# A change to a kernel

A Trainium2 kernel in raw Bass. Each change is traced through the code before it is run; then its result is given, and at the end why.

## The inputs

From the reference program:

~~~python
D_MODEL = 1024
BATCH = 1
SEQ = 512
DEPTH = 1
LRU_HEADS = 8
LRU_BLOCK = D_MODEL // 8
D_LRU = LRU_HEADS * LRU_BLOCK
CONV_GROUPS = 4
D_CONV = CONV_GROUPS * (D_MODEL // 8)
D_MIX = D_LRU + D_CONV
D_IN = 2 * D_LRU + 3 * D_CONV
IN_SPLITS = (D_LRU, 2 * D_LRU, 2 * D_LRU + D_CONV, 2 * D_LRU + 2 * D_CONV)
LRU_CONV_W = 4
LRU_PADS = ((LRU_CONV_W - 1, 0), (0, LRU_CONV_W - 1))
LRU_C = 8.0
SHORT_CONV_W = 3
PEER_HEADS = 8
PEER_QDIM = 256
PEER_HALF = PEER_QDIM // 2
N_KEYS = 128
N_EXPERTS = N_KEYS * N_KEYS
PEER_TOPK = 16
PEER_CHUNK = 128
LN_EPS = 1e-5
RMS_EPS = 1e-6
ALPHA = (2.0 * DEPTH) ** 0.25
BETA = (8.0 * DEPTH) ** -0.25
kernel_name = "hymba_griffin_shortconv_peer_encoder_block"
_drawn_inputs = setup_inputs
def setup_inputs(seed: int = 0) -> dict:
    key = jax.random.key(seed)
    ks = jax.random.split(key, 28)
    f32 = jnp.float32
    L = DEPTH
    def nrm(k, shape, scale):
        return jax.random.normal(k, shape, f32) * scale
    a0 = jax.random.uniform(ks[10], (L, 2, D_LRU), f32, minval=0.9, maxval=0.999)
    p = a0 ** (1.0 / LRU_C)
    lam = jnp.log(p) - jnp.log1p(-p)
    return {
        "x": nrm(ks[0], (BATCH, SEQ, D_MODEL), 1.0),
        "ln_emb_g": 1.0 + nrm(ks[1], (D_MODEL,), 0.02),
        "ln_emb_b": nrm(ks[2], (D_MODEL,), 0.02),
        "w_in": nrm(ks[3], (L, D_MODEL, D_IN), D_MODEL ** -0.5),
        "lru_conv_w": nrm(ks[4], (L, 2, LRU_CONV_W, D_LRU), LRU_CONV_W ** -0.5),
        "lru_conv_b": nrm(ks[5], (L, 2, D_LRU), 0.01),
        "lru_wa": nrm(ks[6], (L, 2, LRU_HEADS, LRU_BLOCK, LRU_BLOCK), LRU_BLOCK ** -0.5),
        "lru_ba": nrm(ks[7], (L, 2, D_LRU), 0.01),
        "lru_wx": nrm(ks[8], (L, 2, LRU_HEADS, LRU_BLOCK, LRU_BLOCK), LRU_BLOCK ** -0.5),
        "lru_bx": nrm(ks[9], (L, 2, D_LRU), 0.01),
        "lru_lambda": lam,
        "conv_w": nrm(ks[11], (L, SHORT_CONV_W, D_CONV), SHORT_CONV_W ** -0.5),
        "norm_lru_g": 1.0 + nrm(ks[12], (L, D_LRU), 0.02),
        "norm_conv_g": 1.0 + nrm(ks[13], (L, D_CONV), 0.02),
        "w_out": nrm(ks[14], (L, D_MIX, D_MODEL), BETA * D_MIX ** -0.5),
        "ln1_g": 1.0 + nrm(ks[15], (L, D_MODEL), 0.02),
        "ln1_b": nrm(ks[16], (L, D_MODEL), 0.02),
        "peer_wq": nrm(ks[17], (L, D_MODEL, PEER_HEADS * PEER_QDIM), D_MODEL ** -0.5),
        "peer_k1": nrm(ks[18], (L, N_KEYS, PEER_HALF), PEER_HALF ** -0.5),
        "peer_k2": nrm(ks[19], (L, N_KEYS, PEER_HALF), PEER_HALF ** -0.5),
        "peer_u": nrm(ks[20], (L, N_EXPERTS, D_MODEL), D_MODEL ** -0.5),
        "peer_v": nrm(ks[21], (L, N_EXPERTS, D_MODEL), BETA),
        "ln2_g": 1.0 + nrm(ks[22], (L, D_MODEL), 0.02),
        "ln2_b": nrm(ks[23], (L, D_MODEL), 0.02),
    }
def setup_inputs(seed=0):
    import zlib
    import numpy as np
    out = dict(_drawn_inputs(seed))
    spreads = {}
    factors = {'lru_ba': 20.279, 'lru_bx': 6.741, 'norm_conv_g': 2.694, 'ln2_g': 7.967, 'ln2_b': 8.217}
    for name, (base, spread) in spreads.items():
        noise = np.random.default_rng([zlib.crc32(name.encode()), seed]).standard_normal(out[name].shape)
        drawn = base * np.exp(spread * noise) if base else spread * noise
        out[name] = __import__('jax').numpy.asarray(drawn.astype(out[name].dtype))
    for name, factor in factors.items():
        out[name] = (out[name] * factor).astype(out[name].dtype)
    return out
~~~

## The kernel

This version passes the check below. Parts that the changes do not touch are left out, as marked.

~~~python
from contextlib import ExitStack
from dataclasses import dataclass
from typing import Callable
import numpy as np
import concourse.bass as bass
from concourse import mybir
F32 = mybir.dt.float32
F32R = mybir.dt.float32r
BF16 = mybir.dt.bfloat16
U32 = mybir.dt.uint32
I32 = mybir.dt.int32
ALU = mybir.AluOpType
ACT = mybir.ActivationFunctionType
AX = mybir.AxisListType
P = 128
T, D = 512, 1024
TB, KD = T // P, D // P
HALF_D = D // 2
HEADS = 8
CONV = 4
MIX = HEADS + CONV
LRU_W, SHORT_W = 4, 3
LRU_C = 8.0
QH, TOPK = 8, 16
WIDE = NARROW = 4
CANDS = WIDE * TOPK + (TOPK - WIDE) * NARROW
KEYS = 128
SLOTS = QH * TOPK
# ... lines 29 to 31 left out
DT = TB - 1
DTOK = DT * P
QC = 2 * QH
QUERIES_LAST = 3
BY_QUERIES = QC + QUERIES_LAST
MADE = 96
# ... lines 38 to 64 stand in the diff
PC_SHORT, PC_GAIN, PC_EMB_G, PC_EMB_B, PC_LN1_G, PC_LN1_B, PC_END = 0, 12, 24, 32, 40, 48, 56
COL_X, COL_GATE, COL_CB, COL_CC, COL_CX = 0, HEADS, 2 * HEADS, 2 * HEADS + CONV, 2 * HEADS + 2 * CONV
class Chain:
    def __init__(self, eng, sem):
        self.eng, self.sem, self.n = eng, sem, 0
# ... lines 70 to 73 left out
def after(eng, sem, count):
    if not isinstance(count, int) or count > 0:
        eng.wait_ge(sem, count)
def build(nc, a, out, gates_dram, act_dram):
    ctx = ExitStack()
    with ctx:
        sem = lambda name: ctx.enter_context(nc.semaphore(name))
        sb = lambda name, shape, dt=F32: ctx.enter_context(nc.sbuf_tensor(name, shape, dt))
        bank = [ctx.enter_context(nc.psum_tensor(f"bank{i}", [P, 512], F32)) for i in range(8)]
        h = sb("h", [P, TB, D])
        ident = sb("ident", [P, P])
        iota = sb("iota", [P, KEYS])
# ... lines 86 to 97 stand in the diff
        shared = feed_room.rearrange("p (i t) -> p i t", t=P)
        feed = ExpertFeed(a, sem, feed_room, act_dram, gates_dram)
        with ExitStack() as rs:
            rb = lambda name, shape, dt=F32: rs.enter_context(nc.sbuf_tensor(name, shape, dt))
# ... lines 102 to 115 stand in the diff
                        mixed.sync(eng)
                        asked.sync(eng)
                        made.sync(eng)
# ... lines 119 to 144 left out
class Programs:
# ... lines 146 to 150 left out
    released: Callable | None = None
# ... lines 152 to 214 stand in the diff
        self.gain, self.shift, self.whole, self.hi, self.lo = gain, shift, whole, hi, lo
        self.turned, self.whole_ready, self.hi_ready, self.ready = (sem(f"{name}_{n}") for n in (
            "turned", "whole_ready", "hi_ready", "split"))
    def turn(self, eng, tb, k):
        ins = self.nc.tensor.transpose(self.bank[k][:, tb * P:(tb + 1) * P], self.h[:, tb, k * P:(k + 1) * P],
                                       self.ident[:, :])
        if tb == TB - 1:
            ins.then_inc(self.turned, 1)
    def shape(self, eng, k):
        eng.wait_ge(self.turned, k + 1)
        after(eng, self.ready, k - 1)
        self.nc.scalar.activation(self.whole[:, k % 2, :], self.bank[k][:, :], ACT.Identity,
                                  scale=self.gain[:, k:k + 1], bias=self.shift[:, k:k + 1]).then_inc(self.whole_ready, 1)
# ... lines 228 to 233 left out
def in_one_place(nc, sb, name, shape):
# ... lines 235 to 241 stand in the diff
    hT_hi, hT_lo = acts.xhi, acts.xlo
# ... lines 243 to 275 left out
    turner = ByChannel(nc, sem, "hT", h, bank, ident, pB[:, PC_EMB_G:PC_EMB_G + KD],
# ... lines 277 to 282 left out
    consts_ready, sp_ready, exp_lam = (sem(n) for n in ("consts_ready", "softplus_ready", "exp_lambda"))
# ... lines 284 to 298 left out
    order = []
# ... lines 300 to 316 left out
    made = list(range(HEADS, MIX)) + list(range(HEADS))
    LOWER_BY_DVE = HX + 5
    out_bank = lambda tb, i, half: bank[(4, 0)[i] + 2 * (tb % 2) + half]
    def sync(eng):
        for tb in range(TB):
            eng.dma_start(h[:, tb, :], a["x"][0, tb * P:(tb + 1) * P, :]).then_inc(x_loaded[tb], 16)
        for n, c in enumerate(order):
            after(eng, w_lo_ready, n - NW + 1)
            eng.dma_start(acts.raw[n % NW][:, :], a["w_in_chunks"][c]).then_inc(w_loaded[n % NW], 16)
# ... lines 326 to 335 stand in the diff
        link = Chain(eng, pool_chain)
        G.memset(ones[:, :], 1.0)
        link(G.memset(ident[:, :], 0.0))
        link(G.affine_select(out=ident[:, :], in_=ident[:, :], compare_op=ALU.not_equal, fill=1.0,
# ... lines 340 to 347 stand in the diff
        eng.wait_ge(consts_ready, 1)
# ... lines 349 to 358 left out
        def head_output(g):
            eng.wait_ge(scan_ready, g + 1)
            eng.wait_ge(w_lo_ready, min(LOWER_BY_DVE + 2 * g + 2, len(order)))
            link(G.tensor_tensor(out=hd[:, 0, :], in0=hd[:, 0, :], in1=hd[:, 1, :], op=ALU.add))
            eng.wait_ge(z_used_act, n_act(HX + 2 * g + 1))
            G.tensor_tensor(out=y[:, g, :], in0=y[:, g, :], in1=hd[:, 0, :], op=ALU.mult).then_inc(y_ready, 1)
# ... lines 365 to 367 left out
            G.tensor_tensor(out=sq[:, int(g == 0), :], in0=y[:, g, :], in1=y[:, g, :], op=ALU.mult).then_inc(sq_ready, 1)
            if g:
                eng.wait_ge(sq_ready, i + 1)
                G.tensor_tensor(out=sq[:, 1, :], in0=sq[:, 1, :], in1=sq[:, 0, :], op=ALU.add).then_inc(total_ready, 1)
                eng.wait_ge(total_ready, g + 1)
        def conv_squares():
# ... lines 374 to 377 left out
            G.tensor_tensor(out=sq[:, 0, :], in0=sq[:, 0, :], in1=sq[:, 1, :], op=ALU.add).then_inc(total_ready, 1)
            eng.wait_ge(total_ready, 1)
        for tb in range(TB):
            invert_root(tb)
        G.memset(prods[:, :], 0.0).then_inc(prods_zero, 1)
# ... lines 383 to 385 left out
        for n in range(2, HX):
            w_lower(n)
            if n // 2 <= TB:
# ... lines 389 to 391 left out
                else:
                    G.tensor_tensor(out=blk, in0=blk, in1=ln[:, 1, :], op=ALU.add).then_inc(h_ready, 1)
# ... lines 394 to 404 left out
    def scalar(eng):
        eng.dma_start(pB[:, :], a["row_params"]).then_inc(p_loaded, 16)
# ... lines 407 to 413 left out
        link = Chain(eng, act_chain)
# ... lines 415 to 482 left out
        link = Chain(eng, dve_chain)
# ... lines 484 to 491 left out
        for tb in range(TB):
# ... lines 493 to 509 left out
        V.tensor_scalar(out=ln[:, :, :], in0=ln[:, :, :], scalar1=ALPHA, scalar2=None,
                        op0=ALU.mult).then_inc(ln_ready, 1)
        eng.wait_ge(p_loaded, 32)
        neg, mag, e, s, s2, poly = (t16[:, i, :] for i in range(6))
        V.tensor_scalar(out=hb[:, :], in0=pA[:, PC_BA:PC_BA + 32], scalar1=0.5, scalar2=None, op0=ALU.mult)
        link(V.tensor_scalar(out=neg, in0=pA[:, PC_LAM:PC_LAM + 16], scalar1=-1.0, scalar2=None, op0=ALU.mult))
        V.tensor_tensor(out=mag, in0=neg, in1=pA[:, PC_LAM:PC_LAM + 16], op=ALU.max).then_inc(exp_lam, 1)
# ... lines 517 to 629 left out
        for tb in range(TB):
# ... lines 631 to 645 left out
    def tensor(eng):
        mm = nc.tensor.matmul
        eng.wait_ge(consts_ready, 1)
        for tb in range(TB):
# ... lines 650 to 679 left out
        def sum_squares(i):
            eng.wait_ge(total_ready, (HEADS, 1)[i])
            for tb in range(TB):
                at = i * TB + tb
# ... lines 684 to 703 left out
        def in_parts(tb, i, c, halves, first, last):
            if tb == 1:
                at = made.index(c) + 1
# ... lines 707 to 732 left out
        for tb in range(1, TB):
# ... lines 734 to 758 left out
        G.tensor_tensor(out=rs[:, tb, :], in0=mv[:, tb, 1:2], in1=small[:, 2:3], op=ALU.add).then_inc(closing_chain, 1)
        eng.wait_ge(closing_chain, tb + 1)
        G.tensor_tensor(out=rs[:, tb, :], in0=rs[:, tb, :], in1=small[:, 0:1], op=ALU.pow).then_inc(rstd_ready, 1)
    return Programs(sync, tensor, scalar, vector, gpsimd, heads_done, normalised, out_used, inverted)
class ActPipeline:
    UB = 3
    def __init__(self, nc, a, sem, sb, bank, xhi, xlo):
        self.nc, self.bank, self.xhi, self.xlo = nc, bank, xhi, xlo
        self.turned_rows = a["peer_u_turned"]
        shared = [in_one_place(nc, sb, f"u_raw{i}", [P, D]) for i in range(self.UB)]
        self.raw, self.raw_parts = ([pair[i] for pair in shared] for i in range(2))
        self.hi = [sb(f"ut_hi{i}", [P, KD, P], F32R) for i in range(2)]
        self.lo = [sb(f"ut_lo{i}", [P, KD, P], F32R) for i in range(2)]
        self.loaded = [sem(f"u_loaded{i}") for i in range(self.UB)]
        self.hi_ready, self.lo_ready = sem("ut_hi_ready"), sem("ut_lo_ready")
        self.done, self.ready = sem("act_done"), sem("gelu_ready")
        self.stored = [sem(f"act_stored{i}") for i in range(GELS // 2)]
# ... lines 776 to 791 left out
    def product(self, eng, m, r, b=2):
# ... lines 793 to 805 left out
    def gelu(self, eng, m, r, b=2):
# ... lines 807 to 812 left out
    def lower(self, eng, m, r):
        eng.wait_ge(self.hi_ready, m + 1)
        self.nc.gpsimd.tensor_tensor(out=self.lo[r % 2][:, :, :], in0=self.by_channel(r),
                                     in1=self.hi[r % 2][:, :, :].bitcast(F32), op=ALU.subtract).then_inc(self.lo_ready, 1)
    def lower_by_vector(self, eng, m, r):
        eng.wait_ge(self.hi_ready, m + 1)
        self.nc.vector.tensor_tensor(out=self.lo[r % 2][:, :, :], in0=self.by_channel(r),
                                     in1=self.hi[r % 2][:, :, :].bitcast(F32), op=ALU.subtract).then_inc(self.lo_ready, 1)
class Selection:
    def __init__(self, nc, sem, sb, name, heads, iota, top, pos, key):
        self.nc, self.iota, self.top, self.pos, self.key = nc, iota, top, pos, key
        self.place = sb(f"place_{name}", [P, 2, heads, TOPK], U32)
        self.placef = sb(f"placef_{name}", [P, 2, heads * TOPK], BF16)
        self.keyf = sb(f"keyf_{name}", [P, heads, 2, TOPK], BF16)
        self.iotab = sb(f"iotab_{name}", [P, TOPK], BF16)
        self.hit = sb(f"hit_{name}", [P, heads, TOPK, TOPK], BF16)
        self.sel = sb(f"sel_{name}", [P, 3, heads * TOPK])
        self.ex = sb(f"ex_{name}", [P, heads, TOPK])
        self.total = sb(f"total_{name}", [P, heads])
        self.less_max, self.exp_ready = sem(f"less_max_{name}"), sem(f"exp_ready_{name}")
    def constants(self, link):
        link(self.nc.vector.tensor_copy(self.iotab[:, :], self.iota[:, 0:TOPK]))
    def places(self, link, tb, q, n):
        V, heads = self.nc.vector, slice(q, q + n)
        V.tensor_tensor(out=self.ex[:, 0:n, :], in0=self.top[:, tb, heads, :],
                        in1=self.top[:, tb, heads, 0:1].broadcast_to([P, n, TOPK]),
                        op=ALU.subtract).then_inc(self.less_max, 1)
        chosen, size = self.pos[:, tb, heads, :], n * TOPK
        by_row, by_narrow = (self.place[:, i, 0:n, :] for i in range(2))
        V.tensor_scalar(out=by_row, in0=chosen, scalar1=4, scalar2=None, op0=ALU.logical_shift_right)
        link(V.tensor_scalar(out=by_narrow, in0=chosen, scalar1=2, scalar2=None, op0=ALU.logical_shift_right))
        link(V.tensor_copy(self.keyf[:, 0:n, :, :], self.key[:, tb, heads, :, :]))
        row, col = (self.placef[:, i, 0:size].rearrange("p (q k) -> p q k", k=TOPK) for i in range(2))
        link(V.scalar_tensor_tensor(out=row, in0=by_narrow, scalar=float(WIDE * (NARROW - 1)), in1=by_row,
                                    op0=ALU.subtract, op1=ALU.max))
        wide, narrow = by_row.bitcast(F32), by_narrow.bitcast(F32)
        V.scalar_tensor_tensor(out=wide, in0=row, scalar=-float(TOPK), in1=chosen, op0=ALU.mult, op1=ALU.add)
        link(V.scalar_tensor_tensor(out=narrow, in0=row, scalar=-float(NARROW), in1=chosen, op0=ALU.mult, op1=ALU.add))
        link(V.scalar_tensor_tensor(out=col, in0=narrow, scalar=float(WIDE * (TOPK - NARROW)), in1=wide,
                                    op0=ALU.subtract, op1=ALU.max))
    def match(self, link, side, n):
        V, shape = self.nc.vector, [P, n * TOPK, TOPK]
        link(V.tensor_tensor(out=self.hit[:, 0:n, :, :].rearrange("p q k j -> p (q k) j"),
                             in0=self.placef[:, side, 0:n * TOPK].unsqueeze(2).broadcast_to(shape),
                             in1=self.iotab[:, :].unsqueeze(1).broadcast_to(shape), op=ALU.is_equal))
# ... lines 858 to 860 left out
    def weigh(self, link, side, n):
        hit = self.hit[:, 0:n, :, :]
        link(self.nc.vector.tensor_tensor(
            out=hit, in0=hit, in1=self.keyf[:, 0:n, side, :].unsqueeze(2).broadcast_to([P, n, TOPK, TOPK]), op=ALU.mult))
# ... lines 865 to 867 left out
    def softmax(self, eng, link, count, n, dst):
        V = self.nc.vector
        eng.wait_ge(self.exp_ready, count)
        link(V.tensor_reduce(self.total[:, 0:n], self.ex[:, 0:n, :], AX.X, ALU.add))
# ... lines 872 to 880 stand in the diff
        self.nc.scalar.activation(self.ex[:, 0:n, :], self.ex[:, 0:n, :], ACT.Exp).then_inc(self.exp_ready, 1)
class GatherPath:
    def __init__(self, nc, a, sem, sb, x):
        self.nc, self.x = nc, x
        self.table = a["peer_rows"]
        self.tile = [sb(f"gathered{i}", [P, 2 * D]) for i in range(RING)]
        self.rows = sb("expert_rows", [P, SLOTS], I32)
        self.gate = sb("expert_gates", [P, SLOTS])
        self.act = sb("expert_acts", [P, SLOTS])
        self.gel = sb("expert_gelus", [P, SLOTS])
        self.sum = sb("gather_sum", [P, D])
        self.listed = sem("rows_listed")
        self.loaded = [sem(f"tile_gathered{i}") for i in range(RING)]
        self.dotted, self.gelu_ready, self.weighed, self.added = (sem(n) for n in (
            "gather_dotted", "gather_gelu", "gather_weighed", "gather_added"))
    @staticmethod
    def products(ops):
        return (ops + 1) // 2
    @staticmethod
    def sums(ops):
        return ops // 2
# ... lines 902 to 909 stand in the diff
                                          ).then_inc(self.loaded[q % RING], 16)
    def use(self, eng, i):
        if i % 2:
            self.add(eng, i // 2)
        else:
            self.dot(eng, i // 2)
    def dot(self, eng, q):
        half = self.tile[q % RING][:, 0:D]
# ... lines 918 to 920 left out
    def weigh(self, eng, q):
        eng.wait_ge(self.dotted, q + 1)
        self.nc.scalar.activation(self.gel[:, q:q + 1], self.act[:, q:q + 1], ACT.Gelu).then_inc(self.gelu_ready, 1)
        eng.wait_ge(self.gelu_ready, q + 1)
        self.nc.scalar.activation(self.gel[:, q:q + 1], self.gel[:, q:q + 1], ACT.Copy,
                                  scale=self.gate[:, q:q + 1]).then_inc(self.weighed, 1)
    def add(self, eng, q):
        V, half, weight = self.nc.vector, self.tile[q % RING][:, D:2 * D], self.gel[:, q:q + 1]
# ... lines 929 to 936 left out
class ExpertFeed:
    SLOT = 4
    GATE_ROWS = 56
    G_PAIRS = 4
    def __init__(self, a, sem, shared, act_dram, gates_dram):
        self.v_rows, self.act_dram = a["peer_rows"][:, D:2 * D], act_dram
        self.g_rows = gates_dram.rearrange("c j b a t -> c j (b a t)")
        at = 0
        def part(columns):
            nonlocal at
            at += columns
            return shared[:, at - columns:at]
        self.v_raw = [part(D) for _ in range(self.SLOT)]
        self.g_in = [part(2 * DTOK) for _ in range(self.G_PAIRS)]
        assert at <= self.GATE_ROWS * P
        self.v_loaded = [sem(f"v_loaded{i}") for i in range(self.SLOT)]
        self.g_loaded = [sem(f"g_loaded{i}") for i in range(self.G_PAIRS)]
        self.a_loaded = [sem(f"a_loaded{i}") for i in range(2)]
# ... lines 955 to 973 left out
    def load_a(self, eng, c):
        eng.dma_start(self.a_in[c % 2][:, :], self.act_dram[c]).then_inc(self.a_loaded[c % 2], 16)
# ... lines 976 to 985 left out
    def load_first(self, eng, i):
# ... lines 987 to 992 left out
        elif i == self.SLOT + 1:
# ... lines 994 to 1000 stand in the diff
    sb = lambda name, shape, dt=F32: st.enter_context(nc.sbuf_tensor(name, shape, dt))
# ... lines 1002 to 1009 left out
    rep = sb("rep", [P, TB, KEYS])
    best = sb("best", [P, 2, TB, TOPK])
    cand = sb("cand", [P, TB, CANDS])
# ... lines 1013 to 1018 stand in the diff
    wq_loaded = [sem(f"wq_loaded{i}") for i in range(NW)]
# ... lines 1020 to 1046 left out
    def scalar(eng):
        def wq_upper(n):
            eng.wait_ge(wq_loaded[n % NW], 16 * (n // NW + 1))
            after(eng, q_done, n - 1)
            S.activation(wq_hi[n % 2][:, :, :], wq[n % NW][:, :, :], ACT.Copy).then_inc(wq_hi_ready, 1)
# ... lines 1052 to 1058 left out
        S.activation(keysT[:, :, :], bank[6][:, 0:2 * P].rearrange("p (s k) -> p s k", s=2),
                     ACT.Copy).then_inc(kt_ready, 1)
        for n in range(QC):
            eng.wait_ge(q_done, n + 1)
            after(eng, s_done, n - 1)
            S.activation(qT[:, n % 2, :], bank[4 + n % 2][:, :], ACT.Copy).then_inc(qT_ready, 1)
            if n + 2 < QC:
                wq_upper(n + 2)
# ... lines 1067 to 1075 stand in the diff
        def wq_lower(n):
            eng.wait_ge(wq_hi_ready, n + 1)
            G.tensor_tensor(out=wq_lo[n % 2][:, :, :], in0=wq[n % NW][:, :, :],
                            in1=wq_hi[n % 2][:, :, :].bitcast(F32), op=ALU.subtract).then_inc(wq_lo_ready, 1)
        for tb in range(TB):
# ... lines 1081 to 1083 left out
        for n in range(QC):
# ... lines 1085 to 1090 left out
                eng.wait_ge(turner.turned, KD)
            if 0 < n <= TB:
# ... lines 1093 to 1105 stand in the diff
        held_longer = (2, 3, 6, 7)
        mixed.out_used(eng, DT - 1)
        for tb in range(DT):
# ... lines 1109 to 1112 left out
        for tb in range(DT):
# ... lines 1114 to 1127 left out
        for n in range(QC):
# ... lines 1129 to 1139 left out
            if n == 0:
                eng.wait_ge(keys_loaded, 32)
                tr(bank[6][:, 0:P], keys[:, 0, :], ident[:, :])
                tr(bank[6][:, P:2 * P], keys[:, 1, :], ident[:, :]).then_inc(kt_done, 1)
# ... lines 1144 to 1147 left out
    def vector(eng):
        link = Chain(eng, chain)
# ... lines 1150 to 1152 left out
        def top16(src, spare, vals, places):
# ... lines 1154 to 1163 left out
            for tb in range(TB):
                ins = V.max_index(places(tb)[:, 8:16], vals(tb)[:, 8:16], spare(tb))
# ... lines 1166 to 1171 stand in the diff
            if side == 1:
                eng.wait_ge(s_used, n + 1)
                for rows, cols, at in ((slice(0, WIDE), slice(0, TOPK), slice(0, WIDE * TOPK)),
                                       (slice(WIDE, TOPK), slice(0, NARROW), slice(WIDE * TOPK, CANDS))):
                    shape = [P, TB, rows.stop - rows.start, cols.stop]
                    ins = V.tensor_tensor(out=cand[:, :, at].rearrange("p t (a b) -> p t a b", b=cols.stop),
                                          in0=best[:, 0, :, rows].unsqueeze(3).broadcast_to(shape),
                                          in1=best[:, 1, :, cols].unsqueeze(2).broadcast_to(shape), op=ALU.add)
                link(ins)
# ... lines 1181 to 1196 stand in the diff
        eng.wait_ge(qT_ready, QC)
# ... lines 1198 to 1219 stand in the diff
            "p c (h a t) -> p c h a t", h=2, a=2)
# ... lines 1221 to 1234 stand in the diff
            picks.constants(link)
            def select(tb, part):
                q, n = heads_of(tb)
                if part == 0:
                    picks.places(link, tb, q, n)
                elif part in (1, 4):
                    picks.match(link, part // 4, n)
                elif part in (2, 5):
# ... lines 1243 to 1256 stand in the diff
                b, t, u = n // GROUPS, n % GROUPS * NT, n % 2
                eng.wait_ge(selT_ready, b + 1)
                after(eng, g_done, n - 1)
                shape = [P, 2, NT, KEYS]
                V.tensor_tensor(out=hot[:, u, :, :, :],
# ... lines 1262 to 1275 stand in the diff
                            select(tb, part)
                for i in range(FAR_BY[m], FAR_BY[m + 1]):
                    far.use(eng, i)
# ... lines 1279 to 1290 stand in the diff
                    eng.wait_ge(g_copied, (b + 1) * HALF_GROUPS)
                high = int(part >= LOW_PARTS)
                rows, parts, first, nth_part = ((KEYS - LOW, HIGH_PARTS, LOW, part - LOW_PARTS) if high else
                                                (LOW, LOW_PARTS, 0, part))
                size = rows // 2 // parts
                kept, at = nth_part * size, first // 2 + nth_part * size
                eng.dma_start(gates_dram[at:at + size, :, b, :, :].rearrange("c j a t -> j c (a t)"),
                              stage[high][:, kept:kept + size, b % 2, :, :].rearrange("p c a t -> p c (a t)")
                              ).then_inc(g_stored[b % 2][high], 16)
            for m in range(BY_QUERIES, MADE):
                s = m - BY_QUERIES
# ... lines 1302 to 1314 stand in the diff
                acts.gelu_to_store(eng, m, m, m // GELS)
                for n in groups_in(s):
                    b, t, u, half = n // GROUPS, n % GROUPS * NT, n % 2, n // HALF_GROUPS % 2
                    if n % HALF_GROUPS == 0:
                        after(eng, g_stored[half][0], 16 * LOW_PARTS * b)
                        after(eng, g_stored[half][1], 16 * HIGH_PARTS * b)
                    eng.wait_ge(g_done, n + 1)
# ... lines 1322 to 1328 stand in the diff
                if s in TURN_AT:
                    b = TURN_AT[s]
                    eng.wait_ge(selT_done, b + 1)
                    S.activation(selT[:, b, :, :], bank[6][:, 0:3 * P].rearrange("p (a t) -> p a t", a=3),
                                 ACT.Copy).then_inc(selT_ready, 1)
        def tensor(eng):
            for m in range(BY_QUERIES, MADE):
                s = m - BY_QUERIES
                acts.product(eng, m, m)
                for n in groups_in(s):
                    u = n % 2
                    eng.wait_ge(hot_scaled, n + 1)
# ... lines 1341 to 1345 left out
                if s in TURN_AT:
# ... lines 1347 to 1351 left out
                    ins.then_inc(selT_done, 1)
        def sync(eng):
            for m in range(BY_QUERIES, MADE):
                s = m - BY_QUERIES
                acts.load_ahead(eng, m, m)
                acts.store(eng, m, m, act_dram)
# ... lines 1358 to 1379 stand in the diff
    STEPS = KEYS
    CLOSE = STEPS - SLOT
# ... lines 1382 to 1391 left out
    sb = lambda name, shape, dt=F32: st.enter_context(nc.sbuf_tensor(name, shape, dt))
# ... lines 1393 to 1415 left out
    def sync(eng):
        for i in range(GELS // 2):
            eng.wait_ge(acts.stored[i], 16 * (MADE // GELS))
# ... lines 1419 to 1432 left out
        for at, tb in enumerate(LAST):
            for half in range(2):
                cols = slice(half * HALF_D, (half + 1) * HALF_D)
                eng.wait_ge(out_ready, 2 * at + half + 1)
# ... lines 1437 to 1479 left out
    def scalar(eng):
        def v_upper(n):
            r = n % SLOT
            eng.wait_ge(v_loaded[r], 16 * (n // SLOT + 1))
            if n >= SLOT:
                eng.wait_ge(y_done, n - SLOT + 1)
            S.activation(v_hi[r][:, :], v_raw[r][:, :], ACT.Copy).then_inc(v_hi_ready, 1)
        def w_upper(n):
            eng.wait_ge(w_made, n + 1)
            S.activation(w_hi[n % SLOT][:, :], w32[:, n % 2, :], ACT.Copy).then_inc(w_hi_ready, 1)
# ... lines 1490 to 1492 left out
        for n in range(STEPS):
# ... lines 1494 to 1503 left out
            if is_live(n):
                if n < 2 * GELS:
                    eng.wait_ge(acts.stored[m // 2 % 2], 16 * (MADE // GELS))
# ... lines 1507 to 1513 left out
        for tb in range(DT):
# ... lines 1515 to 1517 left out
    def gpsimd(eng):
        for q in range(far.started(FAR_BY[MADE - 1]), SLOTS):
            far.start(eng, q)
        for at, tb in enumerate(LAST):
            eng.wait_ge(var_ready, at + 1)
            G.tensor_tensor(out=rs[:, tb, :], in0=rs[:, tb, :], in1=small[:, 0:1],
                            op=ALU.pow).then_inc(rstd_ready, 1)
    def vector(eng):
# ... lines 1526 to 1539 left out
        def w_lower(n):
            eng.wait_ge(w_hi_ready, n + 1)
            V.tensor_tensor(out=w_lo[n % SLOT][:, :], in0=w32[:, n % 2, :],
                            in1=w_hi[n % SLOT][:, :].bitcast(F32), op=ALU.subtract).then_inc(w_lo_ready, 1)
        def gathered(n):
            for i in range(far_by(n), far_by(n + 1)):
                far.use(eng, i)
        def step(n):
            m = block_of(n)
            more = is_live(n) and m + 1 < KEYS
            if more:
                acts.lower_by_vector(eng, m + 1, m + 1)
            if n > 0:
                gathered(n)
            weights(n)
# ... lines 1555 to 1566 left out
        link = Chain(eng, chain)
# ... lines 1568 to 1583 left out
        def far_block(part):
            if part == 1:
                eng.wait_ge(far.added, SLOTS)
# ... lines 1587 to 1599 left out
        for tb in range(DT):
# ... lines 1601 to 1633 left out
def kernel(**inputs):
# ... lines 1635 to 1646 left out
    gates_dram = nc.dram_tensor("gate_matrix", (PAIRS, P, 2 * DT, 2, HALF), F32, kind="Internal").ap()
    act_dram = nc.dram_tensor("activations", (MADE // 2, P, 2 * DTOK), F32, kind="Internal").ap()
# ... lines 1649 to 1651 left out
~~~

## The check

Each version is built for the chip and then run in the instruction-level simulator with its race detector on. The run must end, and the outputs must be finite and agree with the reference within bounds. A version can fail by a data race, a semaphore race, a deadlock, NaN or inf, wrong values, a read of memory that it has not written, or a refusal by the build. The simulator fills memory that was never written with NaN and refuses most reads of bytes that still belong to an earlier tile.

## Change 1, to the kernel above

~~~diff
--- before.py
+++ after.py
@@ -38,27 +38,21 @@
 RING = 3
 EARLY_HEADS = 4
 GELS = 4
-ST = DT - 1
 NT, HALF = 4, P // 2
 PAIRS = KEYS // 2
 GROUPS = P // NT
 HALF_GROUPS = GROUPS // 2
-BY_POOL = 7
-SELECT_AT = {ST: (0, 0, 0, 0, 1, 1, 1, 1), DT: (2, 2, 3, 3, 4, 4, 5, 5), 0: tuple(range(7, 15)),
-             1: tuple(range(28, 36))}
-TURN_AT = {15: 0, 36: 1}
-HOT_AT, HOT_STEPS = 16, 46
-FIRST_GATHER = 6
+SELECT_AT = {0: (0, 0, 1, 1, 2, 2, 3, 3), DT: (10, 10, 11, 11, 12, 12, 13, 13), 1: tuple(range(14, 22)),
+             2: tuple(range(28, 36))}
+TURN_AT = {9: 0, 23: 1, 37: 2}
+HOT_AT, HOT_STEPS = 10, 52
 def far_ops(m):
     s = m - BY_QUERIES
-    if s < FIRST_GATHER + 2 or 28 <= s < 36:
+    if m < QC - 3 or QC < m and s < HOT_AT + 1:
         return 0
-    return 1 - s % 2 if 9 < s < 15 else 1
-def scatters(m):
-    if m < QC - 3:
-        return 0
-    return 2 if m < QC else 1 if m < BY_QUERIES + BY_POOL else 2
-SCATTERED_BY = [min(SLOTS, sum(scatters(e) for e in range(m))) for m in range(MADE + 1)]
+    if m <= QC:
+        return 1 if m == QC - 3 else 2
+    return 1 - s % 2 if 14 <= s < 22 or 28 <= s < 36 else 1
 FAR_BY = [sum(far_ops(e) for e in range(m)) for m in range(MADE + 1)]
 FAR_FROM = FAR_BY[MADE]
 PC_CONVW, PC_CONVB, PC_BA, PC_BX, PC_LAM = 0, 64, 80, 96, 112
@@ -86,12 +80,11 @@
         small = sb("small", [P, 4])
         ones = small[:, 3:4]
         pB = sb("pB", [P, PC_END])
-        cells = GateCells(nc, sem, sb, gates_dram)
         xhi = sb("xhi", [P, KD, T], F32R)
         xlo = sb("xlo", [P, KD, T], F32R)
         acts = ActPipeline(nc, a, sem, sb, bank, xhi, xlo)
         with ExitStack() as st:
-            mixed = mixer(nc, a, sem, st, bank, h, ident, ones, iota, small, pB, cells, acts)
+            mixed = mixer(nc, a, sem, st, bank, h, ident, ones, iota, small, pB, acts)
         acts.hold_gelus(sb)
         far = GatherPath(nc, a, sem, sb, h[:, DT, :])
         feed_room, feed_parts = in_one_place(nc, sb, "gate_rows_then_feed", [P, ExpertFeed.GATE_ROWS * P])
@@ -102,14 +95,12 @@
             top = rb("top", [P, TB, QH, TOPK])
             pos = rb("pos", [P, TB, QH, TOPK], U32)
             key = rb("key", [P, TB, QH, 2, TOPK], U32)
-            cells.hold(rb)
             with ExitStack() as st:
-                asked = queries(nc, a, sem, st, bank, h, ident, iota, pB, xhi, xlo, acts, act_dram, top, pos, key, mixed,
-                                cells, feed_room, feed_parts)
-            made = gates(nc, sem, bank, ident, iota, acts, far, act_dram, top, pos, key, gates_dram, shared, feed, cells,
-                         asked)
+                asked = queries(nc, a, sem, st, bank, h, ident, iota, pB, xhi, xlo, acts, far, act_dram, top, pos, key,
+                                mixed, feed_room, feed_parts)
+            made = gates(nc, sem, bank, ident, iota, acts, far, act_dram, top, pos, key, gates_dram, shared, feed, asked)
         with ExitStack() as st:
-                used = experts(nc, a, sem, st, bank, h, small, acts, far, act_dram, feed, cells, made, out)
+                used = experts(nc, a, sem, st, bank, h, small, acts, far, act_dram, feed, made, out)
                 with nc.Block() as block:
                     @block.sync
                     def _(eng):
@@ -152,63 +143,6 @@
     normalised: Callable | None = None
     out_used: Callable | None = None
     inverted: Callable | None = None
-class GateCells:
-    ROWS = 16
-    ZEROED = KEYS // ROWS
-    def __init__(self, nc, sem, sb, gates_dram):
-        self.nc = nc
-        self.matrix = gates_dram
-        self.flat = gates_dram.rearrange("c j b a (t o) -> (c j b a t) o", o=1)
-        self.zeros = sb("gate_zeros", [P, 2 * P])
-        self.token = sb("token", [P, 1])
-        self.zeroed, self.listed, self.token_ready = sem("gates_zeroed"), sem("cells_listed"), sem("token_ready")
-        self.landed = [sem(f"gates_landed{i}") for i in range(2)]
-    def hold(self, sb):
-        self.gate = sb("gate_values", [P, SLOTS])
-        self.at = sb("gate_cells", [P, SLOTS], I32)
-        self.row = sb("gate_rows", [P, SLOTS])
-        self.pair = sb("gate_row_pairs", [P, SLOTS], U32)
-        self.within = sb("place_in_pair", [P, 2])
-    def number_tokens(self, eng):
-        self.nc.gpsimd.iota(self.token[:, :], [[0, 1]], base=ST * P, channel_multiplier=1,
-                            allow_small_or_imprecise_dtypes=True).then_inc(self.token_ready, 1)
-    def zero(self, eng, n):
-        at, pairs = slice(n * self.ROWS // 2, (n + 1) * self.ROWS // 2), self.ROWS // 2
-        eng.dma_start(self.matrix[at, :, 2 * ST:2 * ST + 2, :, :].rearrange("c j b a t -> j c (b a t)"),
-                      self.zeros[:, :].unsqueeze(1).broadcast_to([P, pairs, 2 * P])).then_inc(self.zeroed, 16)
-    def place_tokens(self, eng, link):
-        V = self.nc.vector
-        eng.wait_ge(self.token_ready, 1)
-        link(V.tensor_scalar(out=self.within[:, 0:1], in0=self.token[:, :], scalar1=float(ST * P + HALF),
-                             scalar2=float(HALF), op0=ALU.is_ge, op1=ALU.mult))
-        link(V.scalar_tensor_tensor(out=self.within[:, 1:2], in0=self.token[:, :], scalar=float(ST * P),
-                                    in1=self.within[:, 0:1], op0=ALU.add, op1=ALU.add))
-    def list_cells(self, eng, link, sel, q, n):
-        V, at, size = self.nc.vector, slice(q * TOPK, (q + n) * TOPK), n * TOPK
-        i, j, half = sel[:, 0, 0:size], sel[:, 1, 0:size], float(HALF)
-        link(V.tensor_scalar(out=self.at[:, at], in0=i, scalar1=1.0, scalar2=None, op0=ALU.mult))
-        link(V.tensor_scalar(out=self.pair[:, at], in0=self.at[:, at].bitcast(U32), scalar1=1, scalar2=None,
-                             op0=ALU.logical_shift_right))
-        link(V.scalar_tensor_tensor(out=self.row[:, at], in0=j, scalar=2.0 * DTOK / half, in1=i, op0=ALU.mult, op1=ALU.add))
-        link(V.scalar_tensor_tensor(out=self.row[:, at], in0=self.pair[:, at], scalar=2.0 * DTOK * P / half - 2.0,
-                                    in1=self.row[:, at], op0=ALU.mult, op1=ALU.add))
-        link(V.tensor_scalar(out=self.at[:, at], in0=self.row[:, at], scalar1=half, scalar2=self.within[:, 1:2],
-                             op0=ALU.mult, op1=ALU.add))
-        V.sem_inc(self.listed, 1)
-    def scatter(self, eng, k):
-        q = k // TOPK
-        if k == 0:
-            eng.wait_ge(self.zeroed, 16 * self.ZEROED)
-        if k in (0, EARLY_HEADS * TOPK):
-            eng.wait_ge(self.listed, 1 + k // (EARLY_HEADS * TOPK))
-        if k % TOPK == 0 and q > 0:
-            eng.wait_ge(self.landed[(q - 1) % 2], 16 * TOPK * ((q - 1) // 2 + 1))
-        self.nc.gpsimd.indirect_dma_start(
-            out=self.flat, out_offset=bass.IndirectOffsetOnAxis(ap=self.at[:, k:k + 1], axis=0),
-            in_=self.gate[:, k:k + 1], in_offset=None, compute_op=ALU.add).then_inc(self.landed[q % 2], 16)
-    def wait_for_all(self, eng):
-        for i in range(2):
-            eng.wait_ge(self.landed[i], 16 * TOPK * (QH // 2))
 class ByChannel:
     def __init__(self, nc, sem, name, h, bank, ident, gain, shift, whole, hi, lo):
         self.nc, self.h, self.bank, self.ident = nc, h, bank, ident
@@ -235,7 +169,7 @@
     with nc.sbuf_tensor(name, shape, F32) as whole:
         pass
     return whole, sb(f"{name}_parts", shape, F32R)
-def mixer(nc, a, sem, st, bank, h, ident, ones, iota, small, pB, cells, acts):
+def mixer(nc, a, sem, st, bank, h, ident, ones, iota, small, pB, acts):
     V, S, G = nc.vector, nc.scalar, nc.gpsimd
     sb = lambda name, shape, dt=F32: st.enter_context(nc.sbuf_tensor(name, shape, dt))
     NW = 3
@@ -326,10 +260,6 @@
             if n == NW - 1:
                 for i, name in enumerate(("ln_emb_g", "ln_emb_b")):
                     eng.dma_start(ln[:, i, :], a[name].partition_broadcast(P)).then_inc(ln_loaded, 16)
-            if n >= len(order) - cells.ZEROED:
-                if n == len(order) - cells.ZEROED:
-                    eng.wait_ge(consts_ready, 1)
-                cells.zero(eng, n - (len(order) - cells.ZEROED))
             for c in rows_with(n):
                 eng.dma_start(wo[:, c, :], a["w_out"][0, c * P:(c + 1) * P, :]).then_inc(wo_loaded, 16)
     def gpsimd(eng):
@@ -340,8 +270,6 @@
                              base=0, pattern=[[-1, P]], channel_multiplier=1))
         G.iota(iota[:, :], [[1, KEYS]], base=0, channel_multiplier=0,
                allow_small_or_imprecise_dtypes=True)
-        G.memset(cells.zeros[:, :], 0.0)
-        cells.number_tokens(eng)
         G.memset(small[:, 0:1], -0.5)
         G.memset(small[:, 1:2], -1.0)
         G.memset(small[:, 2:3], LN_EPS).then_inc(consts_ready, 1)
@@ -872,9 +800,10 @@
         link(V.reciprocal(self.total[:, 0:n], self.total[:, 0:n]))
         return V.tensor_tensor(out=dst.rearrange("p (q k) -> p q k", q=n), in0=self.ex[:, 0:n, :],
                                in1=self.total[:, 0:n].unsqueeze(2).broadcast_to([P, n, TOPK]), op=ALU.mult)
-    def list_rows(self, link, far):
-        link(self.nc.vector.scalar_tensor_tensor(out=far.rows[:, :], in0=self.sel[:, 0, :], scalar=float(KEYS),
-                                                 in1=self.sel[:, 1, :], op0=ALU.mult, op1=ALU.add))
+    def list_rows(self, link, far, q, n):
+        link(self.nc.vector.scalar_tensor_tensor(
+            out=far.rows[:, q * TOPK:(q + n) * TOPK], in0=self.sel[:, 0, 0:n * TOPK], scalar=float(KEYS),
+            in1=self.sel[:, 1, 0:n * TOPK], op0=ALU.mult, op1=ALU.add))
         self.nc.vector.sem_inc(far.listed, 1)
     def exponent(self, eng, count, n):
         eng.wait_ge(self.less_max, count)
@@ -902,8 +831,8 @@
     def started(self, ops):
         return min(SLOTS, RING + self.sums(ops))
     def start(self, eng, q):
-        if q == 0:
-            eng.wait_ge(self.listed, 1)
+        if q in (0, EARLY_HEADS * TOPK):
+            eng.wait_ge(self.listed, 1 + q // (EARLY_HEADS * TOPK))
         after(eng, self.added, q - RING + 1)
         self.nc.gpsimd.indirect_dma_start(out=self.tile[q % RING][:, :], out_offset=None, in_=self.table,
                                           in_offset=bass.IndirectOffsetOnAxis(ap=self.rows[:, q:q + 1], axis=0),
@@ -994,7 +923,7 @@
             self.load_g(eng, 2)
             self.load_a(eng, 1)
             self.load_g(eng, 3)
-def queries(nc, a, sem, st, bank, h, ident, iota, pB, xhi, xlo, acts, act_dram, top, pos, key, mixed, cells,
+def queries(nc, a, sem, st, bank, h, ident, iota, pB, xhi, xlo, acts, far, act_dram, top, pos, key, mixed,
             room, room_parts):
     V, S, G = nc.vector, nc.scalar, nc.gpsimd
     UB = acts.UB
@@ -1013,6 +942,9 @@
     crep = sb("crep", [P, TB, CANDS])
     picks = Selection(nc, sem, sb, "early", EARLY_HEADS, iota, top, pos, key)
     PICK_AT = 2 * EARLY_HEADS - 1
+    started_by = lambda n: 0 if n < QC - 4 else far.started(FAR_BY[n])
+    weighed_by = lambda n: far.products(FAR_BY[n])
+    assert PICK_AT + 5 <= QC - 4
     ln = sb("ln1", [P, 2, D])
     turner = ByChannel(nc, sem, "x", h, bank[4:] + bank[:4], ident, pB[:, PC_LN1_G:PC_LN1_G + KD],
                        pB[:, PC_LN1_B:PC_LN1_B + KD], qT, xhi, xlo)
@@ -1067,9 +999,13 @@
             acts.upper(eng, n + 1, n + 1, (n + 1) // UB + 1)
             if n == PICK_AT + 1:
                 picks.exponent(eng, 1, EARLY_HEADS)
+            for q in range(weighed_by(n - 1) if n else 0, weighed_by(n)):
+                far.weigh(eng, q)
             acts.gelu_to_store(eng, n, n, n // GELS)
         for m in range(QC, BY_QUERIES):
             acts.upper(eng, m + 1, m + 1, (m + 1) // UB + 1)
+            for q in range(weighed_by(m - 1), weighed_by(m)):
+                far.weigh(eng, q)
             acts.gelu_to_store(eng, m, m, m // GELS)
     def gpsimd(eng):
         link = Chain(eng, pool_chain)
@@ -1093,13 +1029,13 @@
                 blk = h[:, n - 1, :]
                 link(G.tensor_tensor(out=blk, in0=blk, in1=ln[:, 0, :], op=ALU.mult))
                 link(G.tensor_tensor(out=blk, in0=blk, in1=ln[:, 1, :], op=ALU.add))
-            for k in range(SCATTERED_BY[n], SCATTERED_BY[n + 1]):
-                cells.scatter(eng, k)
+            for q in range(started_by(n - 1), started_by(n)):
+                far.start(eng, q)
         for m in range(QC - 1, BY_QUERIES + 1):
             acts.lower(eng, m, m)
-            if QC <= m < BY_QUERIES:
-                for k in range(SCATTERED_BY[m], SCATTERED_BY[m + 1]):
-                    cells.scatter(eng, k)
+            if m <= BY_QUERIES:
+                for q in range(started_by(m - 1) if m >= QC else started_by(m), started_by(m)):
+                    far.start(eng, q)
     def tensor(eng):
         mm, tr = nc.tensor.matmul, nc.tensor.transpose
         free_first = (0, 1, 4, 5)
@@ -1166,6 +1102,8 @@
             return ins
         for n in range(QC):
             q, side = n // 2, n % 2
+            for e in range(FAR_BY[n], FAR_BY[n + 1]):
+                far.use(eng, e)
             eng.wait_ge(s_done, n + 1)
             top16(lambda tb: bank[6 + n % 2][:, tb * P:(tb + 1) * P], lambda tb: rep[:, tb, :],
                   lambda tb: best[:, side, tb, :], lambda tb: key[:, tb, q, side, :]).then_inc(s_used, 1)
@@ -1181,16 +1119,17 @@
                 link(top16(lambda tb: cand[:, tb, :], lambda tb: crep[:, tb, :],
                            lambda tb: top[:, tb, q, :], lambda tb: pos[:, tb, q, :]))
             if n == PICK_AT:
-                cells.place_tokens(eng, link)
-                picks.places(link, ST, 0, EARLY_HEADS)
+                picks.places(link, DT, 0, EARLY_HEADS)
                 picks.match(link, 0, EARLY_HEADS)
                 picks.choose(link, 0, EARLY_HEADS)
             elif n == PICK_AT + 1:
                 picks.match(link, 1, EARLY_HEADS)
                 picks.choose(link, 1, EARLY_HEADS)
             elif n == PICK_AT + 2:
-                link(picks.softmax(eng, link, 1, EARLY_HEADS, cells.gate[:, 0:EARLY_HEADS * TOPK]))
-                cells.list_cells(eng, link, picks.sel, 0, EARLY_HEADS)
+                link(picks.softmax(eng, link, 1, EARLY_HEADS, far.gate[:, 0:EARLY_HEADS * TOPK]))
+                picks.list_rows(link, far, 0, EARLY_HEADS)
+        for e in range(FAR_BY[QC], FAR_BY[QC + 1]):
+            far.use(eng, e)
     def released(eng):
         eng.wait_ge(q_done, QC)
         eng.wait_ge(s_done, QC)
@@ -1198,22 +1137,22 @@
         eng.wait_ge(wq_lo_ready, QC)
         eng.wait_ge(pool_chain, 2 * TB)
     return Programs(sync, tensor, scalar, vector, gpsimd, released)
-def gates(nc, sem, bank, ident, iota, acts, far, act_dram, top, pos, key, gates_dram, shared, feed, cells, asked):
+def gates(nc, sem, bank, ident, iota, acts, far, act_dram, top, pos, key, gates_dram, shared, feed, asked):
     V, S = nc.vector, nc.scalar
     STEPS = MADE - BY_QUERIES
     UB = acts.UB
     LOW = feed.GATE_ROWS
-    LOW_PARTS, HIGH_PARTS = 4, 6
+    LOW_PARTS, HIGH_PARTS = 4, 4
     PARTS = LOW_PARTS + HIGH_PARTS
-    ALL_GROUPS = GROUPS * ST
+    ALL_GROUPS = GROUPS * DT
     assert LOW % (2 * LOW_PARTS) == 0 and (KEYS - LOW) % (2 * HIGH_PARTS) == 0
     groups_by = lambda s: min(max(s - HOT_AT, 0), HOT_STEPS) * ALL_GROUPS // HOT_STEPS
     groups_in = lambda s: range(groups_by(s), groups_by(s + 1))
     last_step = lambda b: next(s for s in range(STEPS) if groups_by(s + 1) >= (b + 1) * HALF_GROUPS)
     first_load = MADE - 8
-    assert last_step(3) + PARTS < first_load + feed.SLOT - BY_QUERIES and SCATTERED_BY[first_load] == SLOTS
+    assert last_step(2 * DT - 1) + PARTS < first_load + feed.SLOT - BY_QUERIES
     weighed_by = lambda s: far.products(FAR_BY[BY_QUERIES + s])
-    started_by = lambda s: far.started(FAR_BY[BY_QUERIES + s]) if s >= FIRST_GATHER else 0
+    started_by = lambda s: far.started(FAR_BY[BY_QUERIES + s])
     with ExitStack() as st:
         sb = lambda name, shape, dt=F32: st.enter_context(nc.sbuf_tensor(name, shape, dt))
         by_half = lambda rows: rows.rearrange("p (c x) t -> p c (x t)", x=2).rearrange(
@@ -1221,14 +1160,14 @@
         stage = (by_half(shared), by_half(sb("stage", [P, KEYS - LOW, P])))
         picks = Selection(nc, sem, sb, "late", QH, iota, top, pos, key)
         sel = picks.sel
-        selT = sb("selT", [P, ST, 3, P])
+        selT = sb("selT", [P, DT, 3, P])
         hot = sb("hot", [P, 2, 2, NT, KEYS])
         chain, sel_ready, selT_done, selT_ready = (sem(n) for n in (
             "dve_chain_gates", "sel_ready", "sel_transposed", "selT_ready"))
         hot_ready, hot_scaled, g_done, g_copied = (sem(n) for n in ("one_hot_ready", "one_hot_scaled", "g_done", "g_copied"))
         g_stored = [[sem(f"g_{part}_stored{i}") for part in ("low", "high")] for i in range(2)]
         nth = {tb: i for i, tb in enumerate(SELECT_AT)}
-        heads_of = lambda tb: (EARLY_HEADS, QH - EARLY_HEADS) if tb == ST else (0, QH)
+        heads_of = lambda tb: (EARLY_HEADS, QH - EARLY_HEADS) if tb == DT else (0, QH)
         def vector(eng):
             link = Chain(eng, chain)
             asked.released(eng)
@@ -1243,14 +1182,11 @@
                     picks.weigh(link, part // 4, n)
                 elif part in (3, 6):
                     if part == 3:
-                        after(eng, selT_done, int(tb == 1))
+                        after(eng, selT_done, {0: 0, DT: 1, 1: 1, 2: 2}[tb])
                     picks.add_up(link, part // 4, n)
                 elif tb == DT:
-                    link(picks.softmax(eng, link, nth[DT] + 1, n, far.gate[:, :]))
-                    picks.list_rows(link, far)
-                elif tb == ST:
-                    link(picks.softmax(eng, link, nth[tb] + 1, n, cells.gate[:, q * TOPK:(q + n) * TOPK]))
-                    cells.list_cells(eng, link, sel, q, n)
+                    link(picks.softmax(eng, link, nth[DT] + 1, n, far.gate[:, q * TOPK:(q + n) * TOPK]))
+                    picks.list_rows(link, far, q, n)
                 else:
                     picks.softmax(eng, link, nth[tb] + 1, QH, sel[:, 2, :]).then_inc(sel_ready, 1)
             def one_hots(n):
@@ -1262,14 +1198,14 @@
                                 in0=iota[:, :].unsqueeze(1).unsqueeze(1).broadcast_to(shape),
                                 in1=selT[:, b, 0:2, t:t + NT].unsqueeze(3).broadcast_to(shape),
                                 op=ALU.is_equal).then_inc(hot_ready, 1)
+                eng.wait_ge(hot_ready, n + 1)
+                V.tensor_tensor(out=hot[:, u, 0, :, :], in0=hot[:, u, 0, :, :],
+                                in1=selT[:, b, 2, t:t + NT].unsqueeze(2).broadcast_to([P, NT, KEYS]),
+                                op=ALU.mult).then_inc(hot_scaled, 1)
             for m in range(BY_QUERIES, MADE):
                 s = m - BY_QUERIES
                 for n in groups_in(s):
                     one_hots(n)
-                if s == BY_POOL:
-                    eng.wait_ge(acts.lo_ready, m + 1)
-                if s >= BY_POOL:
-                    acts.lower_by_vector(eng, m + 1, m + 1)
                 for tb, at in SELECT_AT.items():
                     for part in range(len(at)):
                         if at[part] == s:
@@ -1279,12 +1215,9 @@
         def gpsimd(eng):
             for s in range(STEPS):
                 m = BY_QUERIES + s
-                if s < BY_POOL:
-                    acts.lower(eng, m + 1, m + 1)
+                acts.lower(eng, m + 1, m + 1)
                 for q in range(started_by(s - 1), started_by(s)):
                     far.start(eng, q)
-                for k in range(SCATTERED_BY[m], SCATTERED_BY[m + 1]):
-                    cells.scatter(eng, k)
         def scalar(eng):
             def store_gates(b, part):
                 if part == 0:
@@ -1302,13 +1235,6 @@
                 acts.upper(eng, m + 1, m + 1, (m + 1) // UB + 1)
                 for q in range(weighed_by(s - 1), weighed_by(s)):
                     far.weigh(eng, q)
-                for n in groups_in(s):
-                    b, t, u = n // GROUPS, n % GROUPS * NT, n % 2
-                    eng.wait_ge(hot_ready, n + 1)
-                    for i in range(NT):
-                        ins = S.activation(hot[:, u, 0, i, :], hot[:, u, 0, i, :], ACT.Copy,
-                                           scale=selT[:, b, 2, t + i:t + i + 1])
-                    ins.then_inc(hot_scaled, 1)
                 for tb, at in SELECT_AT.items():
                     if s == at[0] + 1:
                         picks.exponent(eng, nth[tb] + 1, heads_of(tb)[1])
@@ -1322,7 +1248,7 @@
                     made, to = bank[4 + u].rearrange("p (t c a) -> p c a t", t=NT, a=2), slice(t % HALF, t % HALF + NT)
                     S.activation(stage[0][:, :, half, :, to], made[:, 0:LOW // 2, :, :], ACT.Copy)
                     S.activation(stage[1][:, :, half, :, to], made[:, LOW // 2:PAIRS, :, :], ACT.Copy).then_inc(g_copied, 1)
-                for b in range(2 * ST):
+                for b in range(2 * DT):
                     part = s - last_step(b)
                     if 0 <= part < PARTS:
                         store_gates(b, part)
@@ -1358,22 +1284,20 @@
                 i = m - first_load
                 for half in range(2):
                     if i == 0:
-                        eng.wait_ge(g_stored[half][0], 16 * LOW_PARTS * ST)
+                        eng.wait_ge(g_stored[half][0], 16 * LOW_PARTS * DT)
                     elif i == feed.SLOT:
-                        eng.wait_ge(g_stored[half][1], 16 * HIGH_PARTS * ST)
-                if i == feed.SLOT:
-                    cells.wait_for_all(eng)
+                        eng.wait_ge(g_stored[half][1], 16 * HIGH_PARTS * DT)
                 if i >= 0:
                     feed.load_first(eng, i)
         def released(eng):
             for half in range(2):
-                eng.wait_ge(g_stored[half][0], 16 * LOW_PARTS * ST)
-                eng.wait_ge(g_stored[half][1], 16 * HIGH_PARTS * ST)
+                eng.wait_ge(g_stored[half][0], 16 * LOW_PARTS * DT)
+                eng.wait_ge(g_stored[half][1], 16 * HIGH_PARTS * DT)
             eng.wait_ge(g_copied, ALL_GROUPS)
             eng.wait_ge(g_done, ALL_GROUPS)
             eng.wait_ge(hot_scaled, ALL_GROUPS)
         return Programs(sync, tensor, scalar, vector, gpsimd, released)
-def experts(nc, a, sem, st, bank, h, small, acts, far, act_dram, feed, cells, made, out):
+def experts(nc, a, sem, st, bank, h, small, acts, far, act_dram, feed, made, out):
     V, S, G = nc.vector, nc.scalar, nc.gpsimd
     SLOT = feed.SLOT
     TAIL = 2 * (KEYS - MADE)
~~~

### Trace

1. Hunks in order.
 - Constants: `ST`, `BY_POOL`, `FIRST_GATHER`, `scatters` go. `SELECT_AT`, `TURN_AT`, `HOT_AT, HOT_STEPS = 10, 52` and `far_ops` are new.
 - `GateCells` goes, with its buffers, semaphores, zeroing DMAs, memset and iota.
 - `list_rows` takes `q, n`; `far.start` waits on `listed` at q = 0 and q = 64.
 - `queries`: `far.weigh` on ScalarE, `far.start` on Pool, `far.use` on VectorE; early picks are for block DT = 3 and fill `far.gate[:, 0:64]`.
 - `gates`: `selT` has three blocks, VectorE does the one-hot scaling, Pool does every `acts.lower`, HIGH_PARTS is 4, store counts use DT.
 - `experts`: only the signature changes.

2. Far schedule. `far_ops` gives 1, 2, 2, 2 at m = 13..16, then 0 until s = 11 (m = 30). So FAR_BY[13..17] = 0, 1, 3, 5, 7, and FAR_BY[30] = 7. From s = 11 there are 66 steps less 8 odd ones, 58 ops, so FAR_BY[96] = 65 and FAR_BY[95] = 64. `started(64)` = 3 + 32 = 35: gates ends with q = 34 started, and experts begins at `far.started(FAR_BY[MADE - 1])` = 35. The hand-over has no gap.

3. Pool starts in queries. `started_by` is 0 below n = 12, then 3, 3, 3, 4, 5, 6, 6, 6 for n = 12..19. The n loop starts q = 0, 1, 2 at 12 and q = 3 at 15. In the second loop m = 15 is an empty range, m = 16 starts q = 4, m = 17 starts q = 5. In gates, s = 0 runs `range(6, 6)`. Each q is started once.

4. Can these starts lock against VectorE and ScalarE? q = 0 waits `listed` 1, which VectorE raises at n = PICK_AT + 2 = 9, before Pool's n = 12 is needed by anything for n = 9. VectorE does dot 0 at n = 13. ScalarE at n = 14 weighs 0 (`weighed_by` 0 to 1), and VectorE add 0 at n = 14 waits for it. ScalarE's n = 14 wants `q_done` 15 and `s_done` 13; VectorE has passed `s_used` for n = 13 by then. Pool's q = 3 waits `added` 1 from that add. Next round: dot 1 at n = 14, weigh 1 at ScalarE n = 15, add 1 at VectorE n = 15, Pool q = 4 at m = 16. Last: add 2 and dot 3 run after the loop, weigh 2 at ScalarE m = 16, weigh 3 at m = 17, Pool q = 5 at m = 17. Each wait points to an earlier stage on the printed lines; the placing of `wq_lower` and of `acts.lower` inside the n loop is left out.

5. Who writes what the early dot reads? `far.x` is `h[:, DT, :]`. Pool multiplies and adds the LN1 rows for that block at n = 4 through `link`. Pool starts the gather at n = 12, and the dot follows the DMA's semaphore, so the block's last write is behind it, `Chain` being the waiting link whose body is left out. `far.rows[:, 0:64]` and `far.gate[:, 0:64]` are written through `link` before `sem_inc(far.listed, 1)`. The tiles belong to `GatherPath`, made before `queries`. No unwritten read shows.

6. Late half. Block DT runs at s = 10..13 and writes rows and gates 64..127. Pool reads other columns meanwhile, and q = 64 lies past 35, so it is in experts and waits `listed` 2. The order in `nth` is 0, DT, 1, 2, the order in which VectorE runs `places`, so the counts of `less_max` and `exp_ready` agree: exponents at s = 1, 11, 15, 29, softmaxes at 3, 13, 21, 35.

7. Is `sel` overwritten before its transpose? Block 0 is complete at s = 3, turned at 9. DT's part 3 (s = 11) waits `selT_done` 1. Block 1's part 3 (s = 17) needs the same one, since DT is not transposed; DT's softmax goes to `far.gate`, its rows were listed at s = 13 on the same engine with a link. Block 2's part 3 (s = 31) waits for 2. Turns 23 and 37 follow the softmaxes at 21 and 35. That holds.

8. One-hots. ALL_GROUPS = 96 over 52 steps. n = 0 falls at s = 11 (1·96//52 = 1, so in fact s = 10), after turn 9. n = 32 first falls at s = 27, after turn 23; n = 64 at s = 45, after turn 37. The new multiply waits `hot_ready` n + 1 for its own engine's write, which matters because the Trainium skill's VectorE page says the drain does not make a same-engine read-after-write safe. `hot_scaled` rises once per n, and PE waits on it; `g_done` n - 1 guards reuse of `hot[:, u]`.

9. Stores. LOW size 56 // 2 // 4 = 7; HIGH 72 // 2 // 4 = 9, and 4·9 = 36 pairs, rows 28..63. Each half-block spans 16·52/96 = 8.67 steps, against 8 parts. `last_step(5)` = 61, plus 8 = 69, below 96 - 8 + 4 - 19 = 73: the assert holds. Low parts are issued by s = 64; loads begin at s = 69 behind `16 * LOW_PARTS * DT` on each half. All six half-blocks are stored, so the matrix is full without zeroing.

10. Lowering. Pool lowers 15..19 in the second loop of queries and 20..96 in gates. In experts VectorE calls `lower_by_vector(m + 1)`, the same semaphore `lo_ready`. Before, the change of engine was closed by `eng.wait_ge(acts.lo_ready, m + 1)` at `s == BY_POOL`; that wait is removed and the change of engine now falls between gates and experts. Could VectorE's increment for 97 come before Pool's for 96? Its `hi_ready` 98 does not by itself show Pool's 96 complete. What VectorE awaits before `step(0)` is in left-out lines, as is the upper work there, so no printed line proves or disproves it. `gates.released` names no `lo_ready`. This stays the main doubt.

11. Space. `selT` grows by 1.5 KiB per partition; the removed zeros, gate, at, row and pair give back about 3 KiB. No printed use of `cells` or `ST` survives.

12. Weighing. The gather schedule, selection order, stores and one-hots all close on printed lines. The riskiest place is `lo_ready` passing from Pool to VectorE at 96/97, whose guard would be among left-out lines; next is a wait cycle through the early gathers, closed by step 4. No fault that occurs on every schedule follows, so a pass is the likelier outcome, with a semaphore race the first alternative.

Verdict before the run: it passes the check (chance of passing: 71 in 100).

### Result

The version failed with a semaphore race.

~~~text
SemaphoreRace: DVE (I-14077) increments semaphore 104:ut_lo_ready from 97 to 98 and is not ordered after PE (I-5786)'s wait for it >= 97, which can be met by Pool (I-16122) (incremented it to 97) and also by this update: on hardware the wait may pass after either.
~~~

## Trying a fix

Step 10 found it: removing `eng.wait_ge(acts.lo_ready, m + 1)` unguards the hand-over. Pool reaches 97 with block 96, DVE reaches 98 with 97; `hi_ready` orders neither. DVE must first wait for 97. `lower_by_vector` suits best, covering every caller.

~~~diff
--- before.py
+++ after.py
@@ -744,4 +744,5 @@
                                      in1=self.hi[r % 2][:, :, :].bitcast(F32), op=ALU.subtract).then_inc(self.lo_ready, 1)
     def lower_by_vector(self, eng, m, r):
+        after(eng, self.lo_ready, m)
         eng.wait_ge(self.hi_ready, m + 1)
         self.nc.vector.tensor_tensor(out=self.lo[r % 2][:, :, :], in0=self.by_channel(r),
~~~

For block 97 the new wait asks for 97, so VectorE's increment to 98 follows every increment that PE's wait counts. Later calls wait for VectorE's own earlier increments. Pool's 96 needs nothing from block 97, so no cycle is visible. No space is added. The remaining risk is a second fault hidden by this one, or a left-out call that lowers blocks out of order; both look unlikely. Chance of passing: 86 in 100.

The patched version passed the check.

The run confirms that `after(eng, self.lo_ready, m)` removes the race; the patched version was not run on a chip. The patch cures the fault, since VectorE must see 97 before it can make 98. From block 98 on the same line also waits for VectorE's own last subtraction, more order than this hand-over needs. No printed part of the change is given up, and no other printed place needs the same mending.

## Why change 1 failed

An increment that a wait for at least a count did not count is safe when it is ordered after that wait, or after the increments that the wait counted. VectorE's update for block 97 was ordered after neither. In the earlier kernel the wait at `s == BY_POOL` ordered VectorE's first increment after Pool's last.

A chip would be exposed too: PE could read `ut_lo0` while Pool is still writing it, giving wrong values. The Trainium skill's overview says that engines synchronize only through semaphores. How often it would happen is unknown.

The trace in hindsight. Step 10 reached the place and asked the right question: could VectorE's increment "for 97 come before Pool's for 96?" It then said that "no printed line proves or disproves it", and step 12 turned that into a pass, with the guard left to unprinted lines.

The printed code pointed the other way. The only wait shown for a change of engine on `lo_ready` was deleted while the change of engine moved to 96/97. `gates.released` names no `lo_ready`, as step 10 itself noted. `lower_by_vector` waited on `hi_ready` alone, and `step` calls it before `gathered` and `weights`, so in `step` no other printed wait precedes the lower. Step 12 should have ranked this above a pass. Its reason, that no fault "occurs on every schedule", does not support a pass: the race detector reports a missing order, so the fault need not occur on every schedule for the check to fail.

The counts of steps 2, 3 and 9 (the far schedule, the starts, the 69 against 73 assert) hold, though step 9's "rows 28..63" are pairs of rows, the first index of `gates_dram`. Step 8 first put n = 0 at s = 11 and corrected it to s = 10 in the same line. The patched version passed, so the check found no second fault.

To carry over. When a change moves the point at which two engines hand over incrementing one semaphore, check that the second engine's first increment is ordered either after the first engine's last one or after each wait that it could otherwise help to meet. Waiting for the first engine's last count is the plainest way. Treat a deleted handover wait with no printed replacement as a likely race.
